# A change to a kernel

A Trainium2 kernel in raw Bass. Each change is traced through the code before it is run; then its result is given, and at the end why.

## The inputs

From the reference program:

~~~python
D_MODEL = 1024
BATCH = 1
SEQ = 1024
DEPTH = 2
DEC_BATCH = 8
DEC_SEQ = 8
PAST_LEN = 512
PAGE_SIZE = 128
N_EVEN = (DEPTH + 1) // 2
N_ODD = DEPTH // 2
N_HEADS = 8
HEAD_DIM = 64
N_KV_HEADS = 2
KV_GROUP = N_HEADS // N_KV_HEADS
D_ATTN = N_HEADS * HEAD_DIM
D_KV = N_KV_HEADS * HEAD_DIM
N_IDX_HEADS = 8
D_IDX = 64
TOPK_MAX = 256
Q_BLOCK = 128
ROPE_THETA = 10000.0
POOL_WINDOWS = (2, 4, 8, 16)
N_POOL_GROUPS = 4
D_POOL = D_MODEL // 2
D_POOL_GROUP = D_POOL // N_POOL_GROUPS
POOL_BUF = 15
D_IN_EVEN = D_ATTN + 2 * D_KV + N_IDX_HEADS * D_IDX + D_IDX + N_IDX_HEADS + D_POOL
D_OUT_EVEN = D_ATTN + D_POOL
D_SGU = D_MODEL
N_SGU_HEADS = 8
D_SGU_HEAD = D_SGU // N_SGU_HEADS
CHUNK = 128
D_FF = -(-8 * D_MODEL // (3 * 256)) * 256
EPS = 1e-6
kernel_name = 'hybrid_dsa_pool_gmlp_decode_step'
_drawn_inputs = setup_inputs
def setup_inputs(seed: int = 0) -> dict:
    key = jax.random.key(seed)
    ks = jax.random.split(key, 32)
    f32 = jnp.float32
    n_pages = PAST_LEN // PAGE_SIZE
    n_pool = (DEC_BATCH * n_pages * 5) // 4
    def nrm(k, shape, scale=1.0):
        return scale * jax.random.normal(k, shape, f32)
    def gain(k, shape):
        return 1.0 + 0.05 * jax.random.normal(k, shape, f32)
    page_table = jax.random.permutation(ks[6], n_pool)[:DEC_BATCH * n_pages].reshape(DEC_BATCH, n_pages).astype(jnp.int32)
    return {
        'x_prompt': nrm(ks[0], (BATCH, SEQ, D_MODEL)),
        'x_sample': nrm(ks[1], (DEC_BATCH, DEC_SEQ, D_MODEL)),
        'cache_k': nrm(ks[2], (N_EVEN, n_pool, PAGE_SIZE, N_KV_HEADS, HEAD_DIM)),
        'cache_v': nrm(ks[3], (N_EVEN, n_pool, PAGE_SIZE, N_KV_HEADS, HEAD_DIM)),
        'cache_idx_k': nrm(ks[4], (N_EVEN, n_pool, PAGE_SIZE, D_IDX)),
        'state_pool': nrm(ks[5], (N_EVEN, DEC_BATCH, POOL_BUF, D_POOL)),
        'page_table': page_table,
        'norm_mix_pre': gain(ks[7], (DEPTH, D_MODEL)),
        'norm_mix_post': gain(ks[8], (DEPTH, D_MODEL)),
        'norm_ffn_pre': gain(ks[9], (DEPTH, D_MODEL)),
        'norm_ffn_post': gain(ks[10], (DEPTH, D_MODEL)),
        'w_in_even': nrm(ks[11], (N_EVEN, D_MODEL, D_IN_EVEN), D_MODEL ** -0.5),
        'w_out_even': nrm(ks[12], (N_EVEN, D_OUT_EVEN, D_MODEL), D_OUT_EVEN ** -0.5),
        'w_pool_group': nrm(ks[13], (N_EVEN, N_POOL_GROUPS, D_POOL_GROUP, D_POOL_GROUP), D_POOL_GROUP ** -0.5),
        'pool_scale': gain(ks[14], (N_EVEN, D_POOL)),
        'w_in_odd': nrm(ks[15], (N_ODD, D_MODEL, 2 * D_SGU), D_MODEL ** -0.5),
        'sgu_norm_g': gain(ks[16], (N_ODD, D_SGU)),
        'sgu_norm_b': nrm(ks[17], (N_ODD, D_SGU), 0.02),
        'w_spatial': nrm(ks[18], (N_ODD, N_SGU_HEADS, CHUNK, CHUNK), CHUNK ** -0.5),
        'b_spatial': gain(ks[19], (N_ODD, N_SGU_HEADS, CHUNK)),
        'w_out_odd': nrm(ks[20], (N_ODD, D_SGU, D_MODEL), D_SGU ** -0.5),
        'w_ffn_gate_up': nrm(ks[21], (DEPTH, D_MODEL, 2 * D_FF), D_MODEL ** -0.5),
        'w_ffn_down': nrm(ks[22], (DEPTH, D_FF, D_MODEL), D_FF ** -0.5),
    }
def setup_inputs(seed=0):
    import zlib
    import numpy as np
    out = dict(_drawn_inputs(seed))
    spreads = {}
    factors = {'sgu_norm_b': 2.881}
    for name, (base, spread) in spreads.items():
        noise = np.random.default_rng([zlib.crc32(name.encode()), seed]).standard_normal(out[name].shape)
        drawn = base * np.exp(spread * noise) if base else spread * noise
        out[name] = __import__('jax').numpy.asarray(drawn.astype(out[name].dtype))
    for name, factor in factors.items():
        out[name] = (out[name] * factor).astype(out[name].dtype)
    return out
~~~

## The kernel

This version passes the check below. Parts that the changes do not touch are left out, as marked.

~~~python
from contextlib import ExitStack
import numpy as np
import concourse.bass as bass
from concourse import mybir
F32 = mybir.dt.float32
F32R = mybir.dt.float32r
BF16 = mybir.dt.bfloat16
I32 = mybir.dt.int32
ALU = mybir.AluOpType
ACT = mybir.ActivationFunctionType
AX = mybir.AxisListType
ds = bass.ds
P = 128
D = 1024
NB = D // P
SEQ = 1024
# ... lines 17 to 21 left out
HEADS, HD = 8, 64
FF = 2816
FH = FF // P // 2
# ... lines 25 to 28 left out
T = (512, 512 + NS)
HALF = ((1, 512), (2, 288))
NT = (4, 5)
# ... lines 32 to 45 left out
NKEEP = CN["em"][0]
# ... lines 47 to 84 left out
    def __init__(self, name, g, kt, iters, nd, free, layer=0, half=0):
        self.name, self.g, self.kt, self.iters, self.nd, self.free = name, g, kt, iters, nd, free
        self.layer, self.half = layer, half
# ... lines 88 to 100 left out
    for ph in out:
        ph.c0, ph.win = chunk, list(win)
        ph.base = {k: v for k, v in freed.items()}
        ph.prev = [(prev.free[p], freed[prev.free[p], p]) if prev else None for p in (0, 1)]
        ph.hb = FH * gus + 1
# ... lines 106 to 110 left out
        ph.end = {k: v for k, v in freed.items()}
# ... lines 112 to 116 left out
def wait(eng, sem, value):
    if isinstance(value, int):
        if value > 0:
            eng.wait_ge(sem, value)
        return
    eng.wait_ge(sem, value)
    eng.nop(nofuse=True)
def build_kernel(nc, ins, outs):
    ph_list = phases()
    by = {(q.name, q.g, q.layer, q.half): q for q in ph_list}
    def phase(name, g, layer=0, half=0):
        return by[name, g, layer, half]
    with ExitStack() as ctx:
        start = (nc.sbuf_base + 63) // 64 * 64
        cursor = [start]
        def place(name, shape, dt, at=None):
            size = 2 if dt == BF16 else 4
            n = size * int(np.prod(shape[1:]))
            if at is None:
                at = cursor[0]
                cursor[0] = (at + n + 31) // 32 * 32
                assert cursor[0] <= nc.sbuf_usable_end, (name, cursor[0], nc.sbuf_usable_end)
            return nc.alloc_sbuf_tensor_at(name, shape, dt, offset=at), at
        X, x_at = place("resid", [P, NB, T[1]], F32)
        AR, a_at = place("act_split", [P, 2, NB, T[1]], F32R)
        HR, h_at = place("hidden_split", [P, 2, FH, T[1]], F32R)
        Y, y_at = place("mixed", [P, NB, T[1]], F32)
        WR, _ = place("w_raw", [P, 2, FH * P], F32)
        WH, _ = place("w_hi", [P, 2, FH * P], F32R)
        WL, _ = place("w_lo", [P, 2, FH * P], F32R)
        KT, _ = place("keys_t", [P, SEQ + NS], F32)
        IKT, _ = place("idx_keys_t", [P, SEQ + NS], F32)
        VN, _ = place("values", [P, 9, P], F32)
        IW, _ = place("idx_weights", [P, 9, 8], F32)
        SB, sb_at = place("scores1", [P, 3328 + KCOL + 8], F32)
        SA, sa_at = place("scores0", [P, 896], F32)
        SQ, sq_at = place("squares", [P, 2, T[1]], F32)
        TT, tt_at = place("temps", [P, 2, T[1]], F32)
        SS, _ = place("square_sums", [P, 5 * P], F32)
        RT, _ = place("root_rstd", [P, 2, 5], F32)
        CT, _ = place("constants", [P, NKEEP], F32)
        GC, _ = place("gains", [P, 84], F32)
        IDB, _ = place("ident_bf16", [P, P], BF16)
        MCB, _ = place("causal_bf16", [P, P], BF16)
        EB, _ = place("spread_bf16", [NS, DB, NS], BF16)
        IWT, _ = place("idx_weights_t", [8, NS], F32)
        M8, _ = place("top8", [P, 5, 8], F32)
# ... lines 164 to 172 stand in the diff
        RP = over("rope", [P, 2, T[1]], F32, h_at, 5152)
        KN = over("keys_rows", [P, 5, P], F32, h_at, 6304)
        IKN = over("idx_keys_rows", [P, 5, HD], F32, h_at, 6944)
        XN = over("x_rows", [P, 5, D], F32, h_at, 7552)
# ... lines 177 to 200 left out
        QR = over("queries_tile", [P, 4, P], F32, y_at, 4096)
# ... lines 202 to 204 left out
        for q, (base, at) in enumerate(((h_at, 10240), (sb_at, 0), (y_at, 0), (y_at, 2048))):
# ... lines 206 to 219 left out
        ON = over("y_rows", [P, 5, D], F32, a_at, 0)
        PS = ctx.enter_context(nc.psum_tensor("psum", [P, 8, 512], F32))
        PSF = PS[:].rearrange("p b n -> p (b n)")
# ... lines 223 to 228 left out
        IDENT, ONES, TRIL = const("ident"), const("ones"), const("tril")
        sems = {}
        def S(name):
            if name not in sems:
                sems[name] = ctx.enter_context(nc.semaphore(name))
            return sems[name]
        G_MIX_PRE, G_MIX_POST, G_FFN_PRE, G_FFN_POST, G_LN, B_LN, G_POOL = 0, 16, 32, 48, 64, 72, 80
        def gain(base, layer, n):
            return GC[:, base + 8 * layer + n:base + 8 * layer + n + 1]
        def lin(p, g):
            h, w = HALF[g]
            return PS[:, 2 * p:2 * p + h, 0:w]
# ... lines 241 to 243 left out
        def hv(ap, g):
            return ap.rearrange("p (h w) -> p h w", h=HALF[g][0])
# ... lines 246 to 248 left out
        def tiles(g):
            return [(k, P * k, min(P, T[g] - P * k)) for k in range(NT[g])]
        def flat(ap):
            return ap.rearrange("p a n -> p (a n)")
        def norm_at(kind, g, s):
            if kind == "load":
                return g
            return 2 + 4 * g + s
        def r_at(g, s):
            return 2 + 8 * g + s
# ... lines 259 to 263 left out
        SPRE = (1, 3, 6)
# ... lines 265 to 307 left out
        def _(sp):
# ... lines 309 to 312 left out
            def load_chunk(ph, i, p):
# ... lines 314 to 320 left out
                if ph.name == "in":
                    local = 2 * i + p
                    if local < 8:
                        first = 64 * i + (768 if p else 0)
# ... lines 325 to 337 left out
                elif ph.name == "out":
                    first = P * (2 * i + p)
# ... lines 340 to 343 left out
                else:
                    if ph.name == "gu":
                        w, first, row = ins["w_ffn_gate_up"][ph.layer], FF * p + P * (FH * ph.half + i), 0
                    elif ph.name == "dn":
                        w, first, row = ins["w_ffn_down"][ph.layer], P * (2 * i + p), FH * ph.half
# ... lines 349 to 419 left out
            def key_value_pages(q):
                with sp.Fori(0, PGRP) as i:
                    page = sp.value_load(PGT[0:1, ds(i + PGRP * q, 1)], min_val=0, max_val=DB * NPG * 5 // 4 - 1)
                    for dst, name, sem in ((KP[q], "cache_k", "kp_in"), (VP[q], "cache_v", "vp_in")):
                        src = ins[name][0].rearrange("n s h d -> n s (h d)")[ds(page, 1)].rearrange("a s d -> (a s) d")
# ... lines 425 to 457 left out
            for name in ("norm_mix_pre", "norm_mix_post", "norm_ffn_pre", "norm_ffn_post", "sgu_norm_g", "sgu_norm_b", "pool_scale"):
                src = ins[name].rearrange("l (n p) -> (l n) p", p=P)
# ... lines 460 to 512 left out
        def _(pe):
# ... lines 514 to 534 left out
            def a_hi(k):
                return AR[:, 0, k, :]
            def a_lo(k):
# ... lines 538 to 542 left out
            def first_pair(ph, split, m=None, root_at=None):
                g = ph.g
                for p in (0, 1):
                    pe.wait_ge(S("w_lo"), ph.c0 + p + 1)
# ... lines 547 to 549 left out
                    wait(pe, S(f"free_{e}{p}"), ph.base[e, p])
                def products(k, p, parts):
                    at = slice(P * k, P * k + P)
                    for w, x in parts:
                        for b, lo, hi in halves(g):
                            mm = pe.matmul(PS[:, 2 * p + b, 0:hi - lo], w[:, p, at], x(k)[:, lo:hi],
# ... lines 556 to 578 stand in the diff
                    chunk(ph, 0, 1, a_hi, a_lo)
                else:
                    first_pair(ph, split, m, root_at)
                with pe.Fori(1, ph.iters) as i:
                    chunk(ph, i, 0, a_hi, a_lo)
                    chunk(ph, i, 1, a_hi, a_lo)
            def down(ph):
                def ready(k):
                    if k == 0:
                        pe.wait_ge(S("h_lo"), ph.hb - 1)
                    if k == FH - 1:
                        pe.wait_ge(S("h_lo"), ph.hb)
# ... lines 591 to 605 stand in the diff
                if g:
                    for p in (0, 1):
                        pe.wait_ge(S(f"free_a{p}"), phase("in", 0).end["a", p])
                for n in range(NB):
                    wait(pe, S("xt_cp"), 8 * g + n - 1)
                    for k, lo, w in tiles(g):
                        mm = pe.transpose(PSF[:, 1024 * (n % 2) + lo:1024 * (n % 2) + lo + w],
                                          XN[0:w, k, P * n:P * n + P], IDENT[0:w, 0:w])
# ... lines 614 to 620 stand in the diff
                for k, lo, w in tiles(g):
                    mm = pe.transpose(PSF[0:w, (4 + 2 * x) * 512 + P * k:(4 + 2 * x) * 512 + P * k + rows],
                                      src[:, lo:lo + w], idn)
                mm.then_inc(S("nat"), 1)
            def in_stage(g):
                ph = phase("in", g)
                def rotate(local):
                    r = 10 * g + local
                    p = local % 2
                    pe.wait_ge(S(f"free_a{p}"), ph.base["a", p] + local // 2 + 1)
# ... lines 631 to 645 left out
                for local in range(16):
# ... lines 647 to 652 left out
                    if local == 11:
                        c0 = 512 * g
# ... lines 655 to 768 left out
            def attend_sample():
# ... lines 770 to 797 left out
                for b in range(DB + 2):
                    if b + 1 < DB:
                        turn(b + 1)
                    if b < DB:
# ... lines 802 to 806 left out
                        for bank, lo, hi, keys in ((2 * x, 0, PAST, KTB[:, x, :]), (2 * x + 1, PAST, KCOL, KT[:, SEQ:SEQ + NS])):
                            pe.matmul(PS[0:NS, bank, 0:hi - lo], EB[:, b, :], MKS[:, lo:hi], start=True, stop=False)
                            mm = pe.matmul(PS[0:NS, bank, 0:hi - lo], QZ[:, b, :], keys, start=False, stop=True)
                        mm.then_inc(S("qks_mm"), 1)
                    if 2 <= b:
                        values(b - 2)
# ... lines 813 to 820 stand in the diff
                pe.wait_ge(S("ws_m"), 2 * g + 2)
                for q in range(8):
                    pe.transpose(PS[:, 4 + q // 4, P * (q % 4):P * (q % 4) + P], WS[:, q, :], IDENT)
                for q in range(8):
                    mm = pe.transpose(PS[0:NS, 6, NS * q:NS * q + NS], WS8[:, q, :], IDENT[0:NS, 0:NS])
                mm.then_inc(S("ws_t"), 1)
                for local in range(8):
                    chunk(ph, local // 2, local % 2, a_hi, a_lo)
# ... lines 829 to 863 left out
            def result(g):
                for k, lo, w in tiles(g):
                    if k == 0:
                        for p in (0, 1):
                            pe.wait_ge(S(f"free_d{p}"), phase("dn", g, 1, 1).end["d", p])
                    if k >= 2:
                        pe.wait_ge(S("y_cp"), 4 * g + k - 1)
                    for n in range(NB):
                        if k == 0:
                            pe.wait_ge(S("x_new"), 8 * (4 * g + 3) + n + 1)
# ... lines 874 to 879 stand in the diff
            pe.wait_ge(S("s_in"), 32)
            for pg in range(4):
                pe.transpose(PS[:, 7, P * pg:P * pg + DB * BUF], SPN[:, P * pg:P * pg + P],
                             IDENT[0:DB * BUF, 0:DB * BUF]).then_inc(S("setup_pe"), 1)
# ... lines 884 to 920 left out
        def _(act):
# ... lines 922 to 925 left out
            def loop(ph, take, early=False):
                def body(i, last, made=False):
                    for p in (0, 1):
                        wait(act, S("w_used"), ph.c0 + 2 * i + p + 1)
# ... lines 930 to 938 left out
                with act.Fori(1 if early else 0, ph.iters - 1) as i:
                    body(i, False)
                body(ph.iters - 1, True)
            def warm(func):
                act.activation(MX[0:1, 3, 0:1], const("ident")[0:1, 0:1], func).then_inc(S("warm"), 1)
            def root(r, g):
                act.wait_ge(S("n_sum"), r + 1)
                for lo, hi, w in ((0, 4, P), (4, 5, NS)):
                    if lo < NT[g]:
                        ins_ = act.activation(RT[0:w, 0, lo:hi], PS[0:w, 6, 2 * lo:2 * hi].rearrange("p (k a) -> p k a", a=2)[:, :, 0],
                                              ACT.Sqrt, scale=1.0 / D, bias=EPS)
                ins_.then_inc(S("n_rt"), 1)
            def split(a, n, g):
                act.wait_ge(S("a_t"), 8 * (a if a < 2 else 2 + g) + n + 1)
                act.activation(AR[:, 0, n, 0:T[g]], TT[:, n % 2, 0:T[g]], ACT.Copy).then_inc(S("a_hi"), 1)
            def load_x(g):
                dst = Y if g else X
                if g:
                    act.wait_ge(S("s_acc"), 16)
# ... lines 958 to 964 stand in the diff
                if g == 0:
                    for p in (0, 1):
                        hi_part(phase("in", 0), 0, p)
                root(g, g)
                for n in range(NB):
                    split(g, n, g)
# ... lines 971 to 977 left out
            def in_stage(g):
                ph = phase("in", g)
                for local in range(16):
                    p = local % 2
                    act.wait_ge(S("w_used"), ph.c0 + local + 1)
# ... lines 983 to 1024 left out
                for pg in range(4):
                    act.wait_ge(S("pool_mm"), 4 * g + pg + 1)
                    wait(act, S(f"pool_out{pg % 2}"), 16 * (2 * g + pg // 2))
                    act.activation(hv(PHL[pg % 2][:, 0, 0:T[g]], g), aux(pg % 2, g), ACT.Identity,
                                   scale=GC[:, G_POOL + pg:G_POOL + pg + 1]).then_inc(S("pool_hi"), 1)
# ... lines 1030 to 1048 left out
            def index_sample():
                act.wait_ge(S("iqz0"), 1)
                src = IQ[:, :, 512:T[1]].rearrange("p j (b t) -> p j b t", b=DB)
# ... lines 1052 to 1122 left out
            def attend_sample():
                act.wait_ge(S("q_in"), 16 * 9)
                act.wait_ge(S("qz0"), 1)
                src = QR[:, :, 0:NS].rearrange("p j (b t) -> p j b t", b=DB)
# ... lines 1127 to 1141 left out
                for b in range(DB):
# ... lines 1143 to 1146 left out
                    act.activation(PRS[:, b % 2, :], PSF[0:NS, 1024 * (b % 2):1024 * (b % 2) + KCOL], ACT.Exp,
                                   bias=MX[0:NS, 1, b:b + 1], scale=HD ** -0.5, accum_out=MX[0:NS, 2, b:b + 1]).then_inc(S("exps"), 1)
# ... lines 1149 to 1152 left out
                for half in range(2):
                    r = slice(64 * half, 64 * half + 64)
                    for j in range(4):
                        ins_ = act.activation(AR[r, 0, j, 512:T[1]].rearrange("p (b t) -> p b t", b=DB),
                                              PS[r, 7, :].rearrange("p (b h t) -> p h b t", b=DB, h=8)[:, 4 * half + j], ACT.Copy)
                ins_.then_inc(S("osc_hi"), 1)
            def out_like(ph, mp):
# ... lines 1160 to 1166 stand in the diff
            def gate_up(ph):
                g = ph.g
                if g and ph.layer:
                    act.wait_ge(S("z_out"), 16)
                def take(i, p):
                    if p == 0:
                        wait(act, S("free_d0"), ph.base["d", 0] + i + 1)
                        act.activation(TT[:, 0, 0:T[g]], TT[:, 0, 0:T[g]], ACT.Silu).then_inc(S("silu"), 1)
                    else:
                        wait(act, S("free_d1"), ph.base["d", 1] + i + 1)
                        act.activation(flat(HR[:, 0, ds(i, 1), 0:T[g]]), TT[:, 1, 0:T[g]], ACT.Copy).then_inc(S("h_hi"), 1)
                warm(ACT.Silu)
                loop(ph, take, ph.half == 0)
            def down(ph, mp):
                g = ph.g
                def first(i, p):
                    act.activation(hv(flat(Y[:, ds(2 * i + p, 1), 0:T[g]]), g), lin(p, g), ACT.Copy).then_inc(S(f"free_a{p}"), 1)
# ... lines 1184 to 1190 stand in the diff
                root(r_at(g, SPOST[s]), g)
                if s == 3:
                    return
                m = 3 * g + s
                for n in range(NB):
                    base, layer = ((G_FFN_PRE, 0), (G_MIX_PRE, 1), (G_FFN_PRE, 1))[s]
                    act.wait_ge(S("x_new"), 8 * (4 * g + s) + n + 1)
# ... lines 1198 to 1209 stand in the diff
                ph = phase("v", g)
                warm(ACT.Gelu)
                def take(i, p):
                    wait(act, S(f"free_d{p}"), ph.base["d", p] + i + 1)
                    v = flat(Y[:, ds(2 * i + p, 1), 0:T[g]])
# ... lines 1215 to 1218 left out
                act.activation(WM8T[:].rearrange("p g s -> p (g s)"), PS[0:NS, 6, :], ACT.Copy).then_inc(S("wmt"), 1)
                ph = phase("u", g)
                def centred(n):
# ... lines 1222 to 1224 left out
                    act.activation(SQ[:, n % 2, 0:T[g]], Y[:, n, 0:T[g]], ACT.Square).then_inc(S("ln_sq"), 1)
                def scaled(n):
                    act.wait_ge(S("ln_t"), 8 * g + n + 1)
                    act.activation(Y[:, n, 0:T[g]], TT[:, n % 2, 0:T[g]], ACT.Identity, scale=gain(G_LN, 0, n),
                                   bias=gain(B_LN, 0, n)).then_inc(S("ln_z"), 1)
# ... lines 1230 to 1255 left out
            def z_rows(eng, g, n):
                x = 1 - n % 2
                base = (4 + 2 * x) * 512
                ins_ = eng.activation(ZN[:, 0:4, P * n:P * n + P], PSF[:, base:base + 512].rearrange("p (k d) -> p k d", d=P), ACT.Copy)
                if g:
                    ins_ = eng.activation(ZN[0:NS, 4, P * n:P * n + P], PSF[0:NS, base + 512:base + 512 + P], ACT.Copy)
                return ins_
            def result(g):
                if g == 0:
                    split_keys(1)
                for k, lo, w in tiles(g):
                    act.wait_ge(S("y_ps"), 4 * g + k + 1)
                    act.activation(ON[0:w, k, :], PSF[0:w, 3072 - 1024 * (k % 2):3072 - 1024 * (k % 2) + D], ACT.Copy).then_inc(S("y_cp"), 1)
            act.wait_ge(S("setup_pe"), 1)
            act.activation(GC[:], PS[:, 6, 0:84], ACT.Copy).then_inc(S("setup_a"), 1)
            load_x(0)
            act.wait_ge(S("setup_pe"), 5)
            for pg in range(4):
                act.activation(XPE[:, pg, BUF + 512:EXT].rearrange("p (b r) -> p b r", b=DB)[:, :, 0:BUF],
                               PS[:, 7, P * pg:P * pg + DB * BUF].rearrange("p (b r) -> p b r", b=DB), ACT.Copy).then_inc(S("setup_a"), 1)
# ... lines 1276 to 1300 left out
        def _(pool):
# ... lines 1302 to 1325 left out
            def split(a, n, g, src=None, m=0):
# ... lines 1327 to 1329 left out
                src = TT[:, n % 2, 0:T[g]] if src is None else src
                pool.tensor_tensor(AR[:, 1, n, 0:T[g]], src, AR[:, 0, n, 0:T[g]].bitcast(F32), ALU.subtract).then_inc(S("a_lo"), 1)
# ... lines 1332 to 1355 left out
            def split_keys(g):
                n = 512 * (g + 1)
                pool.wait_ge(S("w_lo"), phase("out", g).c0 + 2)
                for kv in range(2):
                    src = slice(64 * kv, 64 * kv + 64)
# ... lines 1361 to 1390 left out
            def post(g, s):
# ... lines 1392 to 1405 left out
            for g in range(2):
# ... lines 1407 to 1410 left out
                for layer in range(2):
# ... lines 1412 to 1414 left out
                    if layer == 0:
                        pool.wait_ge(S("w_used"), phase("dn", g, 0, 1).c0 + 8)
# ... lines 1417 to 1425 left out
                        for n in range(NB):
                            split(a_at_(g, 2), n, g)
                        loop(phase("oo", g))
                        post(g, 2)
        @block.vector
        def _(dve):
            def sum_zero(z):
# ... lines 1433 to 1439 stand in the diff
                dve.wait_ge(S(ready), count + n + 1)
                if n:
                    dve.wait_ge(S(done), count + n)
# ... lines 1443 to 1457 stand in the diff
                    dve.scalar_tensor_tensor(out=TT[:, n % 2, 0:T[g]], in0=src[:, n, 0:T[g]], scalar=gain(base, layer, n),
# ... lines 1459 to 1467 stand in the diff
            rounds = [0]
            def top_max(spans, r):
# ... lines 1470 to 1478 left out
            def top_round(spans, r):
                top_max(spans, r)
                top_mark(spans, r)
            def in_stage(g):
# ... lines 1483 to 1485 left out
                def pool_windows(pg):
# ... lines 1487 to 1491 left out
                    src = XPE[:, pg, 0:n]
                    base = sum((q + 2 + (1 if g == 0 else 0)) for q in range(pg)) + (0 if g == 0 else 18)
# ... lines 1494 to 1497 left out
                    for q in range(pg + 1):
# ... lines 1499 to 1504 left out
                        src = dst
# ... lines 1506 to 1511 left out
                    first = 16 - w
# ... lines 1513 to 1625 left out
            def attend(g):
# ... lines 1627 to 1642 left out
                for kind, t, z, kk in items(g):
# ... lines 1644 to 1647 left out
                    if kind == "qk":
# ... lines 1649 to 1652 left out
                        src = logits(z % 2, t)
                        if t < 4:
                            src = src.rearrange("p c n -> p (c n)")
# ... lines 1656 to 1675 left out
            def attend_sample():
# ... lines 1677 to 1679 left out
                for b in range(DB):
# ... lines 1681 to 1683 left out
                    dve.tensor_scalar(MX[0:NS, 1, b:b + 1], MX[0:NS, 0, b:b + 1], -(HD ** -0.5), None, ALU.mult).then_inc(S("nms"), 1)
# ... lines 1685 to 1688 left out
                    dve.tensor_scalar(pr, pr, MX[0:NS, 3, b:b + 1], None, ALU.mult).then_inc(S("ps_norm"), 1)
# ... lines 1690 to 1697 left out
                ins_.then_inc(S("osc"), 1)
            def out_like(ph, g, s, extra=None):
# ... lines 1700 to 1710 stand in the diff
                g = ph.g
                dve.wait_ge(S("rb"), 3 * g + 2 * ph.layer + 1)
                with dve.Fori(0, ph.iters) as i:
                    wait(dve, S("w_used"), ph.c0 + 2 * i + 1)
                    wait(dve, S("free_d1"), ph.base["d", 1] + i)
                    dve.tensor_tensor(hv(TT[:, 0, 0:T[g]], g), lin(0, g), hv(RB[:, 0:T[g]], g), ALU.mult).then_inc(S("free_d0"), 1)
                    if first is not None:
                        top_max(big, first + i)
                    wait(dve, S("w_used"), ph.c0 + 2 * i + 2)
                    wait(dve, S("gated"), ph.hb + i)
                    wait(dve, S("h_lo"), ph.hb + i)
                    dve.tensor_tensor(hv(TT[:, 1, 0:T[g]], g), lin(1, g), hv(TT[:, 0, 0:T[g]], g), ALU.mult).then_inc(S("free_d1"), 1)
# ... lines 1723 to 1725 left out
                    if first is not None:
                        top_mark(big, first + i)
            def down(ph, s, first=None):
                g = ph.g
                if ph.half == 0:
                    if first is not None:
                        with dve.Fori(0, ph.iters) as i:
                            top_round(big, first + i)
# ... lines 1734 to 1752 stand in the diff
                base, layer = ((G_MIX_POST, 0), (G_FFN_POST, 0), (G_MIX_POST, 1), (G_FFN_POST, 1))[s]
# ... lines 1754 to 1777 stand in the diff
                sum_zero(z)
                dve.wait_ge(S("rb"), 3 * g + 2)
                def body(i):
                    for p in (0, 1):
                        wait(dve, S("w_used"), ph.c0 + 2 * i + p + 1)
                        v = flat(Y[:, ds(2 * i + p, 1), 0:T[g]])
                        dve.tensor_tensor(hv(v, g), lin(p, g), hv(RB[:, 0:T[g]], g), ALU.mult).then_inc(S(f"free_d{p}"), 1)
                    for p in (0, 1):
# ... lines 1786 to 1789 left out
                        dve.tensor_tensor(SS[:, 0:T[g]], SS[:, 0:T[g]], flat(Y[:, ds(n, 1), 0:T[g]]), ALU.add).then_inc(S("lv"), 1)
# ... lines 1791 to 1796 left out
                dve.tensor_tensor(WS[:], WS[:], tril, ALU.mult).then_inc(S("ws_m"), 1)
                tril8 = TRIL[0:NS, 0:NS].unsqueeze(1).to_broadcast([NS, 8, NS])
                dve.tensor_tensor(WS8[:], WS8[:], tril8, ALU.mult).then_inc(S("ws_m"), 1)
# ... lines 1800 to 1802 left out
                for local in range(8):
                    p = local % 2
                    dve.wait_ge(S("w_used"), ph.c0 + local + 1)
                    dve.tensor_tensor(hv(U[:, local, 0:T[g]], g), lin(p, g), hv(RB[:, 0:T[g]], g), ALU.mult).then_inc(S(f"free_d{p}"), 1)
                    if local == 1:
                        dve.wait_ge(S("mean"), g + 1)
                    if 1 <= local <= 3:
                        for n in range(3 * local - 3, min(3 * local, NB)):
                            dve.scalar_tensor_tensor(out=hv(Y[:, n, 0:T[g]], g), in0=aux(0, g), scalar=-1.0 / D, in1=hv(Y[:, n, 0:T[g]], g),
                                                     op0=ALU.mult, op1=ALU.add).then_inc(S("ln_c"), 1)
                    if 2 <= local <= 3:
# ... lines 1814 to 1820 stand in the diff
                        for n in range(4 * local - 24, 4 * local - 20):
                            wait(dve, S("ln_z"), 8 * g + n - 1)
                            dve.wait_ge(S("ln_c"), 8 * g + n + 1)
                            dve.tensor_tensor(TT[:, n % 2, 0:T[g]], Y[:, n, 0:T[g]], spread(g), ALU.mult).then_inc(S("ln_t"), 1)
                a = a_at_(g, 2)
                def rows(n):
# ... lines 1827 to 1829 left out
                    base = (4 + 2 * (1 - n % 2)) * 512
# ... lines 1831 to 1837 left out
                for n in range(NB):
# ... lines 1839 to 1850 left out
                    wait(dve, S("a_lo"), 8 * a + n - 1)
                    dve.tensor_tensor(TT[:, n % 2, 0:T[g]], SQ[:, n % 2, 0:T[g]], U[:, n, 0:T[g]], ALU.mult).then_inc(S("a_t"), 1)
            for k, name in enumerate(("free_d0", "free_d1", "h_lo", "lv")):
                dve.memset(T16[:, k:k + 1], 0.0).then_inc(S(name), 1)
            dve.wait_ge(S("c_in"), 16)
            dve.tensor_copy(IDB[:], IDENT).then_inc(S("setup_d"), 1)
# ... lines 1857 to 1862 stand in the diff
            dve.wait_ge(S("s_in"), 32)
            dve.tensor_copy(EB[:].rearrange("p b c -> p (b c)"), EM[0:NS, :]).then_inc(S("setup_d"), 1)
# ... lines 1865 to 1916 left out
def kernel(**inputs):
# ... lines 1918 to 1924 left out
    for name, a in given.items():
        arrays[f"in_{name}"] = a
        ins[name] = nc.dram_tensor(f"in_{name}", a.shape, mybir.dt.from_np(a.dtype), kind="ExternalInput").ap()
# ... lines 1928 to 1932 left out
~~~

## The check

Each version is built for the chip and then run in the instruction-level simulator with its race detector on. The run must end, and the outputs must be finite and agree with the reference within bounds. A version can fail by a data race, a semaphore race, a deadlock, NaN or inf, wrong values, a read of memory that it has not written, or a refusal by the build. The simulator fills memory that was never written with NaN and refuses most reads of bytes that still belong to an earlier tile.

## Change 1, to the kernel above

~~~diff
--- before.py
+++ after.py
@@ -164,9 +164,9 @@
         MX, _ = place("row_stats", [P, 4, 16], F32)
         PGT, _ = place("pages", [1, DB * NPG], I32)
         T16, _ = place("first_windows", [P, 16], F32)
+        ZERO, _ = place("zero_columns", [P, 16], F32)
         def over(name, shape, dt, base, words):
             return place(name, shape, dt, base + 4 * words)[0]
-        DG = over("diag_rstd", [P, 5, P], F32, tt_at, 0)
         RB = over("root_of_input", [P, T[1]], F32, sa_at, 0)
         IQ = over("idx_queries_t", [P, 4, T[1]], F32, h_at, 0)
         XPE = over("pool_in", [P, 4, EXT], F32, h_at, 2304)
@@ -556,23 +556,36 @@
                                            start=(k == 0 and w is WH and x is a_hi),
                                            stop=(k == ph.kt - 1 and x is a_lo))
                     return mm
+                def squares(k):
+                    if m is None:
+                        return
+                    pe.wait_ge(S("sq_m"), 8 * m + k + 1)
+                    if k == 0:
+                        open_sums()
+                    add_sums(SQ[:, k % 2, :], g).then_inc(S("sq_used"), 1)
+                    if k == NB - 1:
+                        close_sums().then_inc(S("n_sum"), 1)
                 first, second = ((WH, a_hi), (WL, a_hi)), ((WH, a_lo),)
                 for k in range(ph.kt - 2):
                     pe.wait_ge(S("a_hi"), 8 * split + k + 1)
                     for p in (0, 1):
                         products(k, p, first)
+                    squares(k)
                     pe.wait_ge(S("a_lo"), 8 * split + k + 1)
                     for p in (0, 1):
                         products(k, p, second)
                 for p in (0, 1):
                     for k in (ph.kt - 2, ph.kt - 1):
-                        pe.wait_ge(S("a_lo"), 8 * split + k + 1)
                         if m is not None and p and k == ph.kt - 1:
                             spread(root_at, g)
-                        mm = products(k, p, first + second)
+                        if p == 0:
+                            pe.wait_ge(S("a_hi"), 8 * split + k + 1)
+                        products(k, p, first)
+                        if p == 0:
+                            squares(k)
+                            pe.wait_ge(S("a_lo"), 8 * split + k + 1)
+                        mm = products(k, p, second)
                     mm.then_inc(S("w_used"), 1)
-                    if m is not None and p == 0:
-                        token_sums(g, "ss_m", 8 * m + 8)
             def linear(ph, split=None, m=None, root_at=None):
                 if split is None:
                     chunk(ph, 0, 0, a_hi, a_lo)
@@ -591,15 +604,31 @@
                 with pe.Fori(0, ph.iters) as i:
                     chunk(ph, i, 0, h_hi, h_lo, ready)
                     chunk(ph, i, 1, h_hi, h_lo)
+            def open_sums():
+                pe.matmul(PS[:, 6, 0:10], ONES, ZERO[:, 0:10], start=True, stop=False)
+            def add_sums(src, g):
+                for k, lo, w in tiles(g):
+                    mm = pe.matmul(PS[0:w, 6, 2 * k:2 * k + 1], src[:, lo:lo + w], ONES[:, 0:1], start=False, stop=False)
+                return mm
+            def close_sums():
+                return pe.matmul(PS[:, 6, 0:10], ONES, ZERO[:, 0:10], start=False, stop=True)
             def token_sums(g, sem, value):
                 pe.wait_ge(S(sem), value)
                 for k, lo, w in tiles(g):
                     mm = pe.matmul(PS[0:w, 6, 2 * k:2 * k + 1], SS[:, lo:lo + w], ONES[:, 0:1], start=True, stop=True)
                 mm.then_inc(S("n_sum"), 1)
+            def block_sums(mp, g):
+                open_sums()
+                pe.wait_ge(S("ss_p"), 7 * (mp + 1))
+                add_sums(SS, g)
+                pe.wait_ge(S("sq_p"), 8 * mp + NB)
+                add_sums(SQ[:, 1, :], g)
+                close_sums().then_inc(S("n_sum"), 1)
             def spread(r, g):
-                pe.wait_ge(S("n_dg"), r + 1)
+                pe.wait_ge(S("n_rc"), r + 1)
                 for k, lo, w in tiles(g):
-                    mm = pe.matmul(PSF[:, 4 * 512 + lo:4 * 512 + lo + w], ONES, DG[:, k, 0:w], start=True, stop=True)
+                    mm = pe.matmul(PSF[:, 4 * 512 + lo:4 * 512 + lo + w], RT[0:w, 1, k:k + 1].to_broadcast([w, P]),
+                                   IDENT[0:w, 0:w], start=True, stop=True)
                 mm.then_inc(S("n_b"), 1)
             def load_x(g):
                 pe.wait_ge(S("x_in"), 64 if g == 0 else 144)
@@ -614,7 +643,7 @@
                     mm.then_inc(S("xt_ps"), 1)
                 if g:
                     pe.wait_ge(S("idx_r"), 16)
-                token_sums(g, "ss_p", 8 * g + 8)
+                block_sums(g, g)
                 spread(g, g)
                 pe.wait_ge(S("xt_cp"), 8 * g + 8)
             def rows_of(src, rows, x, g, idn):
@@ -813,8 +842,7 @@
                     if 1 <= b < DB + 1:
                         turn_probs(b - 1)
             def post(g, s):
-                mp = norm_at("post", g, s)
-                token_sums(g, "ss_p", 8 * mp + 8)
+                block_sums(norm_at("post", g, s), g)
                 spread(r_at(g, SPOST[s]), g)
             def gate(g):
                 ph = phase("u", g)
@@ -874,6 +902,7 @@
                         mm = pe.transpose(PS[0:w, 6 - 2 * (k % 2) + n // 4, P * (n % 4):P * (n % 4) + P], X[:, n, lo:lo + w], IDENT)
                     mm.then_inc(S("y_ps"), 1)
             pe.wait_ge(S("c_in"), 16)
+            pe.wait_ge(S("zero"), 1)
             pe.wait_ge(S("g_in"), 16 * 7)
             pe.transpose(PS[:, 6, 0:84], GN[:], IDENT[0:84, 0:84]).then_inc(S("setup_pe"), 1)
             load_x(0)
@@ -958,7 +987,7 @@
                     act.wait_ge(S("pool_out1"), 32)
                 for n in range(NB):
                     act.wait_ge(S("xt_ps"), 8 * g + n + 1)
-                    wait(act, S("ss_p"), 8 * g + n - 1)
+                    wait(act, S("ss_p"), 7 * g + n - 1)
                     src = PSF[:, 1024 * (n % 2):1024 * (n % 2) + T[g]]
                     act.activation(SQ[:, n % 2, 0:T[g]], src, ACT.Square).then_inc(S("sq_p"), 1)
                     act.activation(dst[:, n, 0:T[g]], src, ACT.Copy).then_inc(S("xt_cp"), 1)
@@ -1160,7 +1189,7 @@
                 g = ph.g
                 def take(i, p):
                     n = 2 * i + p
-                    wait(act, S("ss_p"), 8 * mp + n - 1)
+                    wait(act, S("ss_p"), 7 * mp + n - 1)
                     act.activation(hv(SQ[:, p, 0:T[g]], g), lin(p, g), ACT.Square).then_inc(S("sq_p"), 1)
                     act.activation(hv(flat(Y[:, ds(n, 1), 0:T[g]]), g), lin(p, g), ACT.Copy).then_inc(S(f"free_a{p}"), 1)
                 loop(ph, take)
@@ -1184,7 +1213,7 @@
                 def second(i, p):
                     n = 2 * i + p
                     wait(act, S(f"free_d{p}"), ph.base["d", p] + i + 1)
-                    wait(act, S("ss_p"), 8 * mp + n - 1)
+                    wait(act, S("ss_p"), 7 * mp + n - 1)
                     act.activation(SQ[:, p, 0:T[g]], flat(Y[:, ds(n, 1), 0:T[g]]), ACT.Square).then_inc(S("sq_p"), 1)
                 loop(ph, second if ph.half else first)
             def post(g, s):
@@ -1198,12 +1227,12 @@
                     act.activation(AR[:, 0, n, 0:T[g]], X[:, n, 0:T[g]], ACT.Identity, scale=gain(base, layer, n)).then_inc(S("a_hi"), 1)
                     act.activation(Y[:, n, 0:T[g]], X[:, n, 0:T[g]], ACT.Identity, scale=gain(base, layer, n)).then_inc(S("z_in"), 1)
                     if n >= 2:
-                        act.wait_ge(S("ss_m"), 8 * m + n - 1)
+                        act.wait_ge(S("sq_used"), 8 * m + n - 1)
                     act.activation(SQ[:, n % 2, 0:T[g]], X[:, n, 0:T[g]], ACT.Square).then_inc(S("sq_m"), 1)
+                root(r_at(g, SPRE[s]), g)
                 nxt = (phase("gu", g), phase("v", g), phase("gu", g, 1))[s]
                 act.wait_ge(S("w_used"), nxt.c0 + 1)
                 hi_part(nxt, 1, 0)
-                root(r_at(g, SPRE[s]), g)
                 act.wait_ge(S("n_b"), r_at(g, SPRE[s]) + 1)
                 act.activation(RB[:, 0:T[g]], PSF[:, 2048:2048 + T[g]], ACT.Copy).then_inc(S("rb"), 1)
             def gate(g):
@@ -1433,7 +1462,7 @@
                 dve.memset(SS[:], 0.0).then_inc(S("ss_zero"), 1)
             def add_square(mp, n, p, g, z):
                 wait(dve, S("sq_p"), 8 * mp + n + 1)
-                wait(dve, S("ss_p"), 8 * mp + n)
+                wait(dve, S("ss_p"), 7 * mp + n)
                 dve.wait_ge(S("ss_zero"), z + 1)
                 dve.tensor_tensor(SS[:, 0:T[g]], SS[:, 0:T[g]], SQ[:, p, 0:T[g]], ALU.add).then_inc(S("ss_p"), 1)
             def add_block(ready, done, count, n, g):
@@ -1443,15 +1472,15 @@
                     dve.tensor_tensor(SS[:, 0:T[g]], SS[:, 0:T[g]], SQ[:, n % 2, 0:T[g]], ALU.add).then_inc(S(done), 1)
                 else:
                     dve.tensor_copy(SS[:, 0:T[g]], SQ[:, 0, 0:T[g]]).then_inc(S(done), 1)
-            def diagonals(r, g):
+            def inverse(r, g):
                 dve.wait_ge(S("n_rt"), r + 1)
                 dve.reciprocal(RT[:, 1, 0:NT[g]], RT[:, 0, 0:NT[g]]).then_inc(S("n_rc"), 1)
-                dve.wait_ge(S("n_rc"), r + 1)
-                n = NT[g]
-                dve.tensor_tensor(DG[:, 0:n, :], IDENT.unsqueeze(1).to_broadcast([P, n, P]),
-                                  RT[:, 1, 0:n].unsqueeze(2).to_broadcast([P, n, P]), ALU.mult).then_inc(S("n_dg"), 1)
             def spread(g):
                 return PSF[:, 2048:2048 + T[g]]
+            def scaled(g):
+                if g == 0:
+                    return PS[:, 7:8, :]
+                return PS[:, 4:8, :].rearrange("p (x b) n -> p x b n", b=2)[:, :, 1, P:P + HALF[1][1]]
             def split(a, g, src, base, layer):
                 for n in range(NB):
                     wait(dve, S("a_lo"), 8 * a + n - 1)
@@ -1459,9 +1488,9 @@
                                              in1=spread(g), op0=ALU.mult, op1=ALU.mult).then_inc(S("a_t"), 1)
             def load_x(g):
                 sum_zero(g)
-                for n in range(NB):
+                for n in range(NB - 1):
                     add_square(g, n, n % 2, g, g)
-                diagonals(g, g)
+                inverse(g, g)
                 dve.wait_ge(S("n_b"), g + 1)
                 dve.wait_ge(S("xt_cp"), 8 * g + 8)
                 split(g, g, Y if g else X, G_MIX_PRE, 0)
@@ -1700,11 +1729,15 @@
                 mp = norm_at("post", g, s)
                 z = z_at(g, SZ[s])
                 sum_zero(z)
-                with dve.Fori(0, ph.iters) as i:
+                with dve.Fori(0, ph.iters - 1) as i:
                     for p in (0, 1):
                         add_square(mp, 2 * i + p, p, g, z)
                         if extra:
                             extra(i, p)
+                add_square(mp, NB - 2, 0, g, z)
+                if extra:
+                    extra(ph.iters - 1, 0)
+                    extra(ph.iters - 1, 1)
             big = [(m, score(m + 4)) for m in range(4)]
             BIG0 = 32 + 17
             def gate_up(ph, first=None):
@@ -1734,19 +1767,25 @@
                     return
                 mp, z = norm_at("post", g, s), z_at(g, SZ[s])
                 sum_zero(z)
-                with dve.Fori(0, ph.iters) as i:
+                def total(n, p):
+                    wait(dve, S("w_used"), ph.c0 + n + 1)
+                    y = hv(flat(Y[:, ds(n, 1), 0:T[g]]), g)
+                    dve.tensor_tensor(y, lin(p, g), y, ALU.add).then_inc(S(f"free_d{p}"), 1)
+                with dve.Fori(0, ph.iters - 1) as i:
                     for p in (0, 1):
-                        n = 2 * i + p
-                        wait(dve, S("w_used"), ph.c0 + n + 1)
-                        y = hv(flat(Y[:, ds(n, 1), 0:T[g]]), g)
-                        dve.tensor_tensor(y, lin(p, g), y, ALU.add).then_inc(S(f"free_d{p}"), 1)
-                        add_square(mp, n, p, g, z)
+                        total(2 * i + p, p)
+                        add_square(mp, 2 * i + p, p, g, z)
                     if first is not None:
                         top_round(big, first + i)
+                total(NB - 2, 0)
+                add_square(mp, NB - 2, 0, g, z)
+                total(NB - 1, 1)
+                if first is not None:
+                    top_round(big, first + ph.iters - 1)
             def post(g, s):
                 ph = (phase("out", g), phase("dn", g, 0, 1), phase("oo", g), phase("dn", g, 1, 1))[s]
                 r = r_at(g, SPOST[s])
-                diagonals(r, g)
+                inverse(r, g)
                 dve.wait_ge(S("n_b"), r + 1)
                 for p in (0, 1):
                     dve.wait_ge(S(f"free_{ph.free[p]}{p}"), ph.end[ph.free[p], p])
@@ -1754,24 +1793,16 @@
                 q = 8 * (4 * g + s)
                 if g and s == 0:
                     dve.wait_ge(S("xb_in"), 16)
-                def scale(n):
-                    if n >= 2:
-                        dve.wait_ge(S("x_new"), q + n - 1)
-                    dve.tensor_tensor(TT[:, n % 2, 0:T[g]], Y[:, n, 0:T[g]], spread(g), ALU.mult).then_inc(S("x_t"), 1)
-                scale(0)
                 for n in range(NB):
+                    if n:
+                        dve.wait_ge(S("x_new"), q + n)
+                    dve.tensor_tensor(scaled(g), hv(Y[:, n, 0:T[g]], g), hv(spread(g), g), ALU.mult).then_inc(S("x_t"), 1)
                     dve.wait_ge(S("x_t"), q + n + 1)
-                    dve.scalar_tensor_tensor(out=X[:, n, 0:T[g]], in0=TT[:, n % 2, 0:T[g]], scalar=gain(base, layer, n),
-                                             in1=X[:, n, 0:T[g]], op0=ALU.mult, op1=ALU.add).then_inc(S("x_new"), 1)
-                    if n + 1 < NB:
-                        scale(n + 1)
-                    if s < 3:
-                        if n:
-                            add_block("sq_m", "ss_m", 8 * (3 * g + s), n - 1, g)
+                    dve.scalar_tensor_tensor(out=hv(X[:, n, 0:T[g]], g), in0=scaled(g), scalar=gain(base, layer, n),
+                                             in1=hv(X[:, n, 0:T[g]], g), op0=ALU.mult, op1=ALU.add).then_inc(S("x_new"), 1)
                 if s == 3:
                     return
-                add_block("sq_m", "ss_m", 8 * (3 * g + s), NB - 1, g)
-                diagonals(r_at(g, SPRE[s]), g)
+                inverse(r_at(g, SPRE[s]), g)
             def gate(g):
                 ph = phase("v", g)
                 z = z_at(g, 2)
@@ -1814,7 +1845,7 @@
                         for n in range(5 * local - 10, 3 * local - 1 if local < 3 else NB):
                             add_block("ln_sq", "ln_ss", 8 * g, n, g)
                     if local == 4:
-                        diagonals(r_at(g, 4), g)
+                        inverse(r_at(g, 4), g)
                     if local == 6:
                         dve.wait_ge(S("n_b"), r_at(g, 4) + 1)
                     if local >= 6:
@@ -1857,6 +1888,7 @@
             dve.tensor_scalar(MCB[:], TRIL, 1.0, -MASK, ALU.subtract, ALU.mult).then_inc(S("setup_d"), 1)
             dve.memset(RT[:], 1.0).then_inc(S("setup_d"), 1)
             dve.memset(XPE[:, :, 0:BUF], 0.0).then_inc(S("halo"), 1)
+            dve.memset(ZERO[:], 0.0).then_inc(S("zero"), 1)
             dve.wait_ge(S("setup_d"), 3)
             dve.wait_ge(S("setup_a"), 1)
             load_x(0)
~~~

### Trace

1. Hunks in order.
- Allocation: `ZERO` [P,16] F32 is placed; the `DG` overlay on `temps` goes.
- `first_pair`: `squares(k)` adds each of 8 SQ blocks into bank 6 on PE, increments `sq_used`, and closes with `n_sum`. The a_hi and a_lo waits are split, and `token_sums(...,"ss_m")` goes.
- PE helpers: `open_sums`, `add_sums`, `close_sums`, `block_sums`. `spread` takes a broadcast RT column as stationary and IDENT as moving, and waits on `n_rc`.
- PE `load_x` and `post` use `block_sums`; PE setup waits on `zero`.
- ACT: `ss_p` factors go from 8 to 7; `sq_used` replaces `ss_m`; `root` moves ahead of `hi_part`.
- DVE: `add_square` uses 7; `diagonals` becomes `inverse`; `scaled(g)` is bank 7 (g=0) or parts of banks 5 and 7 (g=1). Load, `out_like` and `down` add 7 blocks. `post` writes its product to PSUM `scaled(g)` instead of TT and drops `add_block`. `ZERO` gets a memset.

2. `ZERO` and the bank 6 group. The memset increments `zero`, and PE waits for it before anything else that reads it. `open_sums` has start=True over columns 0:10 on 128 partitions, setting the bits on those columns; the `add_sums` calls use start=False, so they add to zero. In `first_pair` the interleaved products go to banks 2p+b, 0 to 3, so their own start flags clear other banks only. Column 2k with k up to 4 is column 8, inside 0:10. The Trainium skill states that a `first_mm` clears only its own bank's bits, so this accumulation holds.

3. Counts of `ss_p`. `add_square` now runs for n = 0..6, 7 increments per norm. In `out_like`, Fori covers i = 0..2 (n = 0..5), then NB-2 = 6. PE waits for 7(mp+1), which is met after n=6. ACT at n=7 waits for 7mp+6, meaning n=5 has been consumed from slot 1: correct. At n=6 it waits for 7mp+5, meaning n=4 is consumed from slot 0: correct. The eighth block stays in SQ slot 1, and PE waits `sq_p` 8mp+8 before reading it. Does the next writer of slot 1 precede that read? The sq_m write for n=1 follows `root`, which waits for `n_sum`, incremented by `close_sums` after the read. The counts agree.

4. `sq_used`. ACT at n≥2 waits for 8m+n-1, so n=2 waits for k=0 consumed, and n=7 for k=5. PE waits for `sq_m` 8m+k+1. At k=6 and 7, `squares` runs only for p=0, once each. Could PE and ACT form a cycle? PE needs a_hi(k) before sq_m(k); ACT issues a_hi(n), z_in, then waits for sq_used of n-2. PE reaches squares(n-2) needing a_lo only up to n-3, and Pool makes a_lo from earlier a_hi and z_in. No cycle appears.

5. Moved `root`. It needs `n_sum` from squares(7) in p=0. PE's `spread` at p=1, k=7 then needs `n_rc`, from DVE `inverse` after `n_rt`. PE does not wait for `hi_part` between these, since both `w_lo` waits are at the head of `first_pair`. It terminates.

6. `spread` reads RT[:,1], written by `reciprocal` with the `n_rc` increment; IDENT is constant. The result is sum over q of r[q]·I[q,j] = r[j] on every row, as with DG. Sum dimension w, output P: shapes agree.

7. DVE `post` operands. The product has Y in SBUF and `spread` in PSUM, one PSUM input; the second instruction has `scaled` in PSUM and X in SBUF. Outputs are fp32, shapes [P,1,512] and [P,2,288]. For g=1 the spread covers bank 4 and bank 5 columns 0:64, while `scaled` takes columns 128:416 of banks 5 and 7: no overlap. The DVE product at n waits for `x_new` q+n, so reuse of the single buffer on DVE is ordered.

8. Does any other engine use banks 5 or 7 while `post` runs? For s = 0, 1, 2, PE is in the next `first_pair`: banks 0 to 3 and 6. It touches banks 4 and 5 only in `spread`, after `n_rc`, which `inverse` gives after DVE's whole loop. Those three posts close.

9. For s = 3 the PE follower is `result(g)`. It waits at k=0 for `free_d` ends, already met before DVE's scaling loop, and then per n:
`pe.wait_ge(S("x_new"), 8 * (4 * g + 3) + n + 1)`
followed by a transpose into `PS[0:w, 6 - 2 * (k % 2) + n // 4, P * (n % 4):...]`.
At k=0, n = 0..3 give bank 6 and n = 4..7 give bank 7.

10. Run with g=0, q = 24. DVE finishes n=4 and raises `x_new` to 29. PE's n=4 wait is 29, so it writes bank 7 columns 0:128. DVE, for n=5, waits only for `x_new` 29, its own increment, and writes all of bank 7. Nothing makes either wait for the other. At n=5, PE waits for 30 and DVE's n=6 product again covers bank 7. DVE's later products would also overwrite the transposes already stored there.

11. Run with g=1, q = 56. PE's n=5 (wait 62) writes bank 7 columns 128:256; DVE's n=6 product (wait 62) writes columns 128:416 of bank 7. Same bytes, same bank and quadrants. Could a line between the PE `post` and `result` cover it? The main-loop order is left out, but after g=1's last post no later stage remains to sit between, and `result` itself gates n by n. Only k≥2 waits for `y_cp`. Before the change the product went to TT in SBUF, so bank 7 was free here. The suspicion stands: the accesses are unordered, and the Trainium skill states that two engines on one bank and quadrant collide.

12. Remaining: `gate` still uses `add_block` with `ln_ss`, and `inverse(r_at(g, 4), g)` keeps the n_rc numbering. `down` runs total(6), add_square(6), total(7): `free_d` counts stay 8.

13. Ranking: the bank 7 conflict between DVE's product in the last `post` and PE's transposes in `result` is met on essentially every schedule, because both are released by the same `x_new` value. Wrong output rows would follow from it, but the race detector should report first. The forecast is a data race on PSUM bank 7.

Verdict before the run: it fails with a data race (chance of passing: 4 in 100).

### Result

The version failed with a data race.

~~~text
PsumBankConflict: PSUM bank conflict (core 0): PE WRITE(psum) and the earlier DVE WRITE(psum) both use PSUM bank 7, partitions 0-31, and nothing orders them: the earlier instruction is DVE instruction #1069 and engine PE is only synchronized with DVE instructions through #1068.
Prior Instruction I-16181 : DVE TensorTensor wait:S[x_new]>=29 out=[dt.float32@psum_set+3584:[[4096, 128], [1, 512]]] in=[dt.float32@mixed_52_set+2880:[[4608, 128], [1, 512]], dt.float32@psum_set+2048:[[4096, 128], [1, 512]]] op=AluOpType.mult  update:S[x_t]++1
Current Instruction I-5844 :  PE Matmult wait:S[x_new]>=29 out=[dt.float32@psum_set+3584:[[4096, 128], [1, 128]]] in=[dt.float32@constants_66_set:[[1408, 128], [1, 128]], dt.float32@resid_49_set+2304:[[4608, 128], [1, 128]]] start_tensor_calc=True stop_tensor_calc=True is_transpose=True tile_size=(128, 128) tile_position=(0, 0) 
~~~

## Trying a fix

Step 10 found this: the message's PE write is the n = 4 transpose in `result(0)`, and the DVE write on bank 7 is the n = 5 product in the last `post`. Both wait for `x_new` 29. PE's bank 7 transposes must wait for all eight updates.

~~~diff
--- before.py
+++ after.py
@@ -899,5 +899,5 @@
                     for n in range(NB):
                         if k == 0:
-                            pe.wait_ge(S("x_new"), 8 * (4 * g + 3) + n + 1)
+                            pe.wait_ge(S("x_new"), 8 * (4 * g + 3) + (n + 1 if n < 4 else NB))
                         mm = pe.transpose(PS[0:w, 6 - 2 * (k % 2) + n // 4, P * (n % 4):P * (n % 4) + P], X[:, n, lo:lo + w], IDENT)
                     mm.then_inc(S("y_ps"), 1)
~~~

From n = 4 on, PE waits for `x_new` 32 or 64, which follows DVE's last write and read of bank 7. The n = 0 to 3 transposes use bank 6, and k = 1 comes after the full wait, so banks 4 and 5 are free too. DVE's last `post` waits for nothing from `result`, so no cycle forms. A second fault in the new bank 6 sums or in left-out users of bank 7 is the remaining risk. Chance of passing: 82 in 100.

The patched version passed the check.

The run confirms that ordering PE's bank 7 transposes after DVE's last update clears the check; nothing was run on a chip. The patch cures the fault for g=0 and g=1, since one line serves both, and keeps the product in PSUM. It gives up the overlap of the n = 4 to 6 transposes with DVE's remaining updates; n = 7 already waited for all eight.

## Why change 1 failed

The deciding rule comes from the message and the Trainium skill's page "PSUM — Partial Sum Buffer": accesses of two engines to one bank and quadrant must be ordered, whichever bytes they touch. Before the change the product went to `TT` in SBUF, so DVE wrote no PSUM bank in this loop. A chip could be harmed too: by that page such accesses, when they coincide, raise an error and lose data, and DVE's later products would overwrite transposes already stored.

The trace in hindsight. The forecast was right, cause included. Step 10 decided it, and steps 8 and 9 narrowed it to s=3. Step 11's g=1 case recounts correctly (56+6 = 62, columns 128:256 inside 128:416), but the failing run stopped before reaching it; it rests on a main-loop order that is left out, as the step says. Step 4's account of Pool's `a_lo` also leans partly on left-out lines. The patched version leaves the lines of `ss_p`, `sq_used` and the moved `root` unchanged and passes, which supports steps 3 to 5.

To carry over. When a temporary moves from SBUF into a PSUM bank, list for each call site which banks the other engines touch at that time, the last stage included, and check that every write and read of the temporary is ordered against every access of another engine to the same bank and quadrant. Two accesses that are released by the same semaphore value, as here, are not ordered by it.
